# A change to a kernel

A Trainium2 kernel in Tile for eight cores. Each change is traced through the code before it is run; then its result is given, and at the end why.

## The inputs

From the reference program:

~~~python
D_MODEL = 1024
BATCH = 1
SEQ = 2048
DEPTH = 1
D_MIX = D_MODEL
D_LRU = D_MIX // 2
LRU_HEADS = 8
LRU_HEAD_DIM = D_LRU // LRU_HEADS
CONV_WIDTH = 4
LRU_C = 8.0
D_GLA = D_MIX - D_LRU
GLA_HEADS = 4
GLA_DV = D_GLA // GLA_HEADS
GLA_DK = GLA_DV // 2
GLA_GATE_RANK = 16
GLA_GATE_NORM = 16.0
GLA_CHUNK = 64
N_GROUPS = 4
EXPERTS_PER_GROUP = 8
N_EXPERTS = N_GROUPS * EXPERTS_PER_GROUP
TOP_K = 2
D_EXPERT = D_MODEL // 2
MOE_BLOCK = 256
D_IN_PROJ = 2 * D_LRU + 2 * GLA_HEADS * GLA_DK + 2 * D_GLA + GLA_GATE_RANK
EPS = 1e-6
kernel_name = "hybrid_rglru_gla_hmoe_adaln"
_drawn_inputs = setup_float32
def setup_float32(seed: int = 0) -> dict:
    key = jax.random.key(0)
    ks = jax.random.split(key, 32)
    f32 = jnp.float32
    L = DEPTH
    qk = GLA_HEADS * GLA_DK
    def nrm(k, shape, scale):
        return jax.random.normal(k, shape, f32) * scale
    a_c = jax.random.uniform(ks[14], (L, D_LRU), f32, 0.9, 0.999)
    a_base = a_c ** (1.0 / LRU_C)
    lru_lambda = jnp.log(a_base) - jnp.log1p(-a_base)
    return {
        "x": nrm(ks[0], (BATCH, SEQ, D_MODEL), 1.0),
        "c": nrm(ks[1], (BATCH, D_MODEL), 1.0),
        "w_ada": nrm(ks[2], (L, D_MODEL, 6 * D_MODEL), D_MODEL ** -0.5),
        "b_ada": nrm(ks[3], (L, 6 * D_MODEL), 0.02),
        "g_mix": 1.0 + nrm(ks[4], (L, D_MODEL), 0.1),
        "g_ffn": 1.0 + nrm(ks[5], (L, D_MODEL), 0.1),
        "g_final": 1.0 + nrm(ks[6], (D_MODEL,), 0.1),
        "w_in": nrm(ks[7], (L, D_MODEL, D_IN_PROJ), D_MODEL ** -0.5),
        "conv_w": nrm(ks[8], (L, CONV_WIDTH, D_LRU), CONV_WIDTH ** -0.5),
        "conv_b": nrm(ks[9], (L, D_LRU), 0.02),
        "lru_wr": nrm(ks[10], (L, LRU_HEADS, LRU_HEAD_DIM, LRU_HEAD_DIM), LRU_HEAD_DIM ** -0.5),
        "lru_br": nrm(ks[11], (L, D_LRU), 0.02),
        "lru_wi": nrm(ks[12], (L, LRU_HEADS, LRU_HEAD_DIM, LRU_HEAD_DIM), LRU_HEAD_DIM ** -0.5),
        "lru_bi": nrm(ks[13], (L, D_LRU), 0.02),
        "lru_lambda": lru_lambda,
        "gla_wa2": nrm(ks[15], (L, GLA_GATE_RANK, qk), GLA_GATE_RANK ** -0.5),
        "gla_ba": nrm(ks[16], (L, qk), 0.02),
        "gla_gnorm": 1.0 + nrm(ks[17], (L, GLA_DV), 0.1),
        "w_out": nrm(ks[18], (L, D_MIX, D_MODEL), D_MIX ** -0.5),
        "w_coarse": nrm(ks[19], (L, D_MODEL, N_GROUPS), D_MODEL ** -0.5),
        "b_coarse": nrm(ks[20], (L, N_GROUPS), 0.01),
        "w_fine": nrm(ks[21], (L, D_MODEL, N_EXPERTS), D_MODEL ** -0.5),
        "b_fine": nrm(ks[22], (L, N_EXPERTS), 0.01),
        "w_gate": nrm(ks[23], (L, N_EXPERTS, D_MODEL, D_EXPERT), D_MODEL ** -0.5),
        "w_up": nrm(ks[24], (L, N_EXPERTS, D_MODEL, D_EXPERT), D_MODEL ** -0.5),
        "w_down": nrm(ks[25], (L, N_EXPERTS, D_EXPERT, D_MODEL), D_EXPERT ** -0.5),
    }
def setup_float32(seed=0):
    import zlib
    import numpy as np
    out = dict(_drawn_inputs(seed))
    spreads = {}
    factors = {'lru_br': 7.129, 'lru_bi': 4.157, 'gla_ba': 7.774, 'b_coarse': 24.418, 'b_fine': 18.445}
    for name, (base, spread) in spreads.items():
        noise = np.random.default_rng([zlib.crc32(name.encode()), seed]).standard_normal(out[name].shape)
        drawn = base * np.exp(spread * noise) if base else spread * noise
        out[name] = __import__('jax').numpy.asarray(drawn.astype(out[name].dtype))
    for name, factor in factors.items():
        out[name] = (out[name] * factor).astype(out[name].dtype)
    return out
def setup_inputs():
    return {k: jnp.asarray(v).astype(jnp.bfloat16) for k, v in setup_float32(0).items()}
~~~

## The kernel

This version passes the check below. Parts that the changes do not touch are left out, as marked.

~~~python
import numpy as np
import ml_dtypes
from concourse import mybir
import concourse.bass as bass
import concourse.tile as tile
from concourse.replica_groups import get_cc_xor_peer_info
F32 = mybir.dt.float32
BF = mybir.dt.bfloat16
U32 = mybir.dt.uint32
I32 = mybir.dt.int32
ALL = ("core_a", "core_b", "hbm")
G = [list(range(8))]
OP = mybir.AluOpType
ACT = mybir.ActivationFunctionType
AX = mybir.AxisListType
EPS = 1e-6
# ... lines 17 to 19 left out
LNEXP = "natural_log_exp_and_others"
def input_shard_spec():
    return {"c": (None, ALL), "w_ada": (None, ALL, None)}
def kernel(tc, ins, outs):
    nc = tc.nc
    V, A, T, GP, SP = nc.vector, nc.scalar, nc.tensor, nc.gpsimd, nc.sync
    out = outs[0]
    ins = {k: v[(slice(None),) * len(v.shape)] for k, v in ins.items()}
    x = ins["x"][0]
    w_in = ins["w_in"][0].rearrange("(k p) f -> p k f", p=128)
    pid = nc.partition_id()
# ... lines 31 to 43 left out
    with ExitStack() as es:
        P = es.enter_context(tc.sbuf_pool(name="P", bufs=1))
        D = es.enter_context(tc.tile_pool(name="D", bufs=1, space=bass.MemoryType.DRAM))
        ePA = es.enter_context(ExitStack())
        PA = ePA.enter_context(tc.sbuf_pool(name="PA", bufs=1, side="right"))
        xt = PA.tile([128, 2, 1024], BF, name="xt")
        e1 = ePA.enter_context(ExitStack())
        P1 = e1.enter_context(tc.sbuf_pool(name="P1", bufs=1))
        mixin = PA.tile([128, 8, 256], BF, name="mixin")
        w_out = PA.tile([128, 8, 1024], BF, name="w_out")
        wr36 = PA.tile([128, 8, 36], BF, name="wr36")
        b36 = PA.tile([1, 36], BF, name="b36")
        bcall = PA.tile([128, 8, 1024], BF, name="bcall")
        bcs3 = [bcall[:, 2 * i:2 * i + 2].rearrange("p a b -> p (a b)").bitcast(F32) for i in range(3)]
        gt1bc, sh2bc, g2bc = bcs3
        ewin = ePA.enter_context(ExitStack())
        PW = ewin.enter_context(tc.sbuf_pool(name="PW", bufs=1, side="right"))
        e0 = e1.enter_context(ExitStack())
        hT = P1.tile([128, 8, 260], BF, name="hT")
        win = PW.tile([128, 8, 2576], BF, name="win")
        bdr = P1.tile([128, 4, 128], BF, name="bdr")
        bdi = P1.tile([128, 4, 128], BF, name="bdi")
        wa2 = P1.tile([16, 256], BF, name="wa2")
        vrow = P1.tile([128, 128], BF, name="vrow")
        P0 = e0.enter_context(tc.sbuf_pool(name="P0", bufs=1))
# ... lines 69 to 73 left out
        ident, trib, gmask = cb[:, 0:128], cb[:, 128:256], cb[:, 256:384]
# ... lines 75 to 83 left out
        SP.dma_start(out=ccol[:], in_=ins["c"].flatten().rearrange("(p o) -> p o", o=1))
        A.dma_start(out=cb[:], in_=cst_d[:, :])
        SP.dma_start(out=wada[:, 0:2048], in_=ins["w_ada"][0, :, 0:2048])
        SP.dma_start(out=xt[:, 0], in_=x[bass.ds(pid * 256, 128), :])
        A.dma_start(out=xh[:], in_=x[bass.ds(((pid + 7) % 8) * 256 + 252, 4), :])
        SP.dma_start(out=xt[:, 1], in_=x[bass.ds(pid * 256 + 128, 128), :])
# ... lines 90 to 95 stand in the diff
        ones = P.tile([128, 128], BF, name="ones")
        V.memset(ones[:], 1.0)
        segm = P.tile([128, 256], F32, name="segm")
        V.memset(segm[:], 1.0)
# ... lines 100 to 102 left out
        y_d = D.tile([2176, 1024], BF, name="y_d")
        h_d = D.tile([2048, 1024], BF, name="h_d")
        vec = P.tile([128, nvec], F32, name="vec")
        x1hi = P.tile([128, 2, 1024], BF, name="x1hi")
        x1lo = P.tile([128, 2, 1024], BF, name="x1lo")
        gt2bc = P.tile([128, 1024], F32, name="gt2bc")
        gfin = P.tile([128, 1024], BF, name="gfin")
# ... lines 110 to 117 left out
        def after(later, earlier, why):
            tc.add_manual_dep(later.ins, earlier.ins.name, mybir.DependencyInfo(mybir.DependencyClass.Sync, mybir.DependencyReason.DATA), reason=why)
            return later
        sp_last = []
        def spd(dep=None, **kw):
            d_ = SP.dma_start(**kw)
            if sp_last:
                tc.add_manual_dep(d_.ins, sp_last[-1].ins.name, mybir.DependencyInfo(mybir.DependencyClass.NoSync, mybir.DependencyReason.DATA), reason="order")
            if dep is not None:
                after(d_, dep, "pace")
            sp_last.append(d_)
            return d_
        def nosync(later, earlier):
            tc.add_manual_dep(later.ins, earlier.ins.name, mybir.DependencyInfo(mybir.DependencyClass.NoSync, mybir.DependencyReason.DATA), reason="order")
            return later
        def ln_(out, in_, prev, **kw):
            pre = A.preload_act_table_set(LNEXP)
            if prev is not None:
                nosync(pre, prev)
            return nosync(A.activation(out, in_, ACT.Ln, **kw), pre)
        def col(n, i=0, k=1):
            return vec[:, off[n] + i:off[n] + i + k]
        with ExitStack() as ep:
            ps = ep.enter_context(tc.psum_pool(name="ps1", bufs=1))
# ... lines 142 to 152 left out
            mall2 = P1.tile([128, 8, 32], F32, name="mall2")
            def mod_part(j0, j1, mall, w_, ps, tag):
                n = j1 - j0
                pm = ps.tile([128, n, 2], F32, name="pm", tag=tag)
                for j in range(n):
                    T.matmul(pm[:, j, :], lhsT=w_[:, j * 128:(j + 1) * 128], rhs=cs[:], start=True, stop=True)
                V.tensor_reduce(mpart[:, j0:j1], pm[:], axis=AX.X, op=OP.add)
                with tc.collective(replica_groups=G, shared_outs=[mall[:]], sems=1) as cc:
                    cc.remote_dma_broadcast_einops(mall[:], mpart[:, j0:j1], remote_sem=cc.sems[0], repeat="R p f -> S p R f")
                    cc.wait_inc(cc.sems[0], 16, acquire=[mall[:]])
                    return cc.last_trigger
# ... lines 164 to 166 left out
            ss = P0.tile([128, 3], F32, name="ss")
# ... lines 168 to 174 left out
            rs = P0.tile([128, 3], F32, name="rs")
# ... lines 176 to 207 left out
            hb = P1.tile([128, 8], F32, name="hb")
# ... lines 209 to 214 left out
            V.tensor_scalar(hT[:, :, 0:4], hh[:], tab[:, 8:9], None, op0=OP.mult)
            for k in range(8):
                src = pxs[k // 2][:, k % 2]
                if k % 2 == 0:
                    A.activation(hT[:, k, 4:260], src, ACT.Identity, scale=gsc1[:, k:k + 1], bias=mod[:, k:k + 1])
                else:
                    hlast = V.tensor_scalar(hT[:, k, 4:260], src, gsc1[:, k:k + 1], mod[:, k:k + 1], op0=OP.mult, op1=OP.add)
            nosync(V.tensor_scalar(sp[:], col("lru_lambda", 0, 4), 0.0, -1.0, op0=OP.min, op1=OP.mult), hlast)
            V.tensor_tensor(sp[:], sp[:], spa[:], op=OP.add)
# ... lines 224 to 230 stand in the diff
                    for bd, nm in ((bdr, "lru_wr"), (bdi, "lru_wi")):
# ... lines 232 to 239 stand in the diff
                spd(out=win[:, :, a_:b_], in_=w_in[:, :, a_:b_])
            GP.iota(iota[:], pattern=[[1, 256]], base=0, channel_multiplier=0, allow_small_or_imprecise_dtypes=True)
            GP.iota(iotap[:], pattern=[[0, 1]], base=0, channel_multiplier=1, allow_small_or_imprecise_dtypes=True)
        M = e1.enter_context(tc.sbuf_pool(name="M", bufs=1))
        with ExitStack() as ep:
            ps = ep.enter_context(tc.psum_pool(name="ps2", bufs=6))
            pacc = ep.enter_context(tc.psum_pool(name="pacc", bufs=1))
            def proj(c0, n, h0=4):
                p = ps.tile([128, 260], F32, name="pp", tag="t")
                for k in range(8):
                    T.matmul(p[0:n, 0:260 - h0], lhsT=win[:, k, c0:c0 + n], rhs=hT[:, k, h0:260], start=(k == 0), stop=(k == 7))
                return p
            tsum = M.tile([128, 4], F32, name="tsum")
            lxb = M.tile([128, 4, 260], BF, name="lxb")
            xcb = M.tile([128, 4, 256], BF, name="xcb")
            tr = M.tile([128, 4, 256], F32, name="tr")
            ti = M.tile([128, 4, 256], F32, name="ti")
            u = M.tile([128, 4, 256], F32, name="u")
            def lx_proj(t):
                p = proj(t * 128, 128, 0)
                V.tensor_copy(lxb[:, t], p[:])
            def lx_conv(t):
# ... lines 262 to 321 stand in the diff
            bl = M.tile([128, 2, 4], F32, name="bl")
            bc4 = bcum[:].rearrange("p j (n c) -> p j n c", c=64)
            V.tensor_copy(bl[:], bc4[:, :, :, 63:64].squeeze(3))
            bdif = M.tile([128, 2, 4, 64], F32, name="bdif")
            for j in range(2):
                V.tensor_tensor(bdif[:, j], bl[:, j].unsqueeze(2).to_broadcast([128, 4, 64]), bc4[:, j], op=OP.subtract)
            ekl = M.tile([128, 2, 256], F32, name="ekl")
            A.activation(ekl[:], bdif[:].rearrange("p j n c -> p j (n c)"), ACT.Exp, scale=1.0 / 16)
            dn = M.tile([128, 2, 4], F32, name="dn")
            A.activation(dn[:], bl[:], ACT.Exp, scale=1.0 / 16)
# ... lines 332 to 337 stand in the diff
                V.tensor_tensor(kk_[:, j], p[:, 0:256], ekl[:, j], op=OP.mult)
            kkm = M.tile([128, 2, 4, 128], BF, name="kkm")
            GP.memset(kkm[:], 0.0)
            for a in range(2):
                pk = ps.tile([128, 2, 2, 64], BF, name="pk", tag="t")
                for j in range(2):
# ... lines 344 to 349 stand in the diff
                A.activation(th[:, qq], th[:, qq], ACT.Ln, scale=-1.0, bias=1.0)
                V.tensor_tensor(e2[:, qq], e2[:, qq], th[:, qq], op=OP.subtract)
                A.activation(e2[:, qq], e2[:, qq], ACT.Exp, scale=0.5)
            pay = M.tile([128, 266], F32, name="pay")
            for j, p in enumerate((pk0, pk1)):
# ... lines 355 to 358 left out
            for n in range(4):
                a, hf = n // 2, (n % 2) * 64
# ... lines 361 to 364 left out
            for n in range(4):
                for j in range(2):
                    dst = st[:, n, j] if n < 3 else pay[:, j * 128:(j + 1) * 128]
                    if n == 0:
                        V.tensor_copy(dst, pkv[n % 2][:, (n // 2) * 2 + j])
                    else:
                        V.scalar_tensor_tensor(dst, st[:, n - 1, j], dn[:, j, n:n + 1], pkv[n % 2][:, (n // 2) * 2 + j], op0=OP.mult, op1=OP.add)
            for q in range(2):
                qq = slice(2 * q, 2 * q + 2)
                V.scalar_tensor_tensor(u[:, qq], u[:, qq], 0.5, e2[:, qq], op0=OP.mult, op1=OP.mult)
            hl = M.tile([128, 4, 256], F32, name="hl")
            lsum = M.tile([128, 4], F32, name="lsum")
            for t in range(4):
                V.tensor_tensor_scan(hl[:, t], aa[:, t], u[:, t], 0.0, op0=OP.mult, op1=OP.add)
# ... lines 379 to 391 stand in the diff
                cc.wait_inc(cc.sems[0], 16, acquire=[payall[:]])
                pay_trig = cc.last_trigger
            for i in range(4):
                spd(dep=pay_trig, out=y_d[i * 512:(i + 1) * 512, :].rearrange("(a p) d -> p a d", p=128), in_=zt[:].unsqueeze(1).to_broadcast([128, 4, 1024]))
            spd(out=y_d[2048:2176, :], in_=zt[:])
            spd(out=wr36[:, :, 0:4], in_=ins["w_coarse"][0].rearrange("(k p) f -> p k f", p=128))
            spd(out=wr36[:, :, 4:36], in_=ins["w_fine"][0].rearrange("(k p) f -> p k f", p=128))
            spd(out=b36[:, 0:4], in_=ins["b_coarse"])
            spd(out=b36[:, 4:36], in_=ins["b_fine"])
            spd(out=gfin[:], in_=ins["g_final"].unsqueeze(0).broadcast_to([128, 1024]))
            for n in range(1, 4):
                A.copy(Lb[:, :, n], st[:, n - 1])
# ... lines 404 to 416 left out
            gs = th
            gt_ = M.tile([128, 4, 256], F32, name="gt_")
# ... lines 419 to 428 left out
            for h in range(4):
                p = proj(2048 + h * 128, 128)
                gt_last = A.activation(gt_[:, h], p[:, 0:256], ACT.Tanh, scale=0.5)
                V.scalar_tensor_tensor(gs[:, h], gt_[:, h], 1.0, p[:, 0:256], op0=OP.add, op1=OP.mult)
            ewin.close()
            WT = es.enter_context(tc.sbuf_pool(name="WT", bufs=1, side="right", reuse_waits="tile"))
            def wtiles(pool, i):
                return tuple(pool.tile([128, 8, 512], BF, name=f"sw{m}{i}") for m in "gu") + (pool.tile([128, 4, 1024], BF, name=f"swd{i}"),)
            def load_static(i, which, dep=None):
                for q in which:
                    dst, src = sww[i][q], (wg_all, wu_all, wd_all)[q]
# ... lines 440 to 446 stand in the diff
            V.tensor_copy(mhl[:, 0], mod[:, 16:48])
            V.tensor_tensor(mhl[:, 1], mod[:, 16:48], mhl[:, 0], op=OP.subtract)
            for i, dst in enumerate((gt1bc, sh2bc, g2bc, gt2bc)):
                for hf in range(2):
                    p = ps.tile([128, 4, 128], F32, name="pbc", tag="t")
                    for j in range(4):
                        for q in range(2):
                            T.matmul(p[:, j], lhsT=mhl[:, q, i * 8 + hf * 4 + j:i * 8 + hf * 4 + j + 1].to_broadcast([128, 128]), rhs=ident,
                                     start=(q == 0), stop=(q == 1))
                    A.copy(dst[:, hf * 512:(hf + 1) * 512], p[:].rearrange("p j c -> p (j c)"))
# ... lines 457 to 472 left out
            for j in range(2):
                V.tensor_scalar(sin[:, j], payall[:, 0, j * 128:(j + 1) * 128], wts[:, 0, j:j + 1], None, op0=OP.mult)
                for r in range(1, 7):
                    dst = sin[:, j] if r < 6 else sinb[:, j]
                    V.scalar_tensor_tensor(dst, payall[:, r, j * 128:(j + 1) * 128], wts[:, r, j:j + 1], sin[:, j], op0=OP.mult, op1=OP.add)
            osq = M.tile([128, 4, 256], BF, name="osq")
            dsts = [po[h // 2][:].rearrange("p n c -> p (n c)")[:, (h % 2) * 256:(h % 2) * 256 + 256] for h in range(4)]
            for h in range(4):
                j = h // 2
                dst = dsts[h]
                for a in range(2):
                    T.matmul(dst[:, a * 128:(a + 1) * 128], lhsT=vt[:, a, h * 128:(h + 1) * 128], rhs=scm[:, a, h], start=True, stop=False)
                    for n in (2 * a, 2 * a + 1):
                        if n > 0:
# ... lines 487 to 505 stand in the diff
        rt = PB.tile([128, 2, 4], F32, name="rt")
        rall = PB.tile([128, 8, 8], F32, name="rall")
        sww[1].append(PB.tile([128, 4, 1024], BF, name="swd1"))
        sww += [wtiles(PB, i) for i in range(2, 4)]
        with ExitStack() as e2s:
            pw_ = e2s.enter_context(tc.psum_pool(name="pw", bufs=1))
            ps = e2s.enter_context(tc.psum_pool(name="ps3", bufs=4))
            C = e2s.enter_context(tc.sbuf_pool(name="C", bufs=1, side="right"))
            x1 = C.tile([128, 2, 1024], F32, name="x1")
            h2f = C.tile([128, 2, 1024], F32, name="h2f")
            h2hi = C.tile([128, 2, 1024], BF, name="h2hi")
            h2lo = C.tile([128, 2, 1024], BF, name="h2lo")
# ... lines 518 to 520 left out
            rs2 = C.tile([128, 2], F32, name="rs2")
            lg = C.tile([128, 2, 36], F32, name="lg")
            pw = [[pw_.tile([128, 512], F32, name=f"pw{a}{hf}") for hf in range(2)] for a in range(2)]
            def wout(a, hf, k0, k1):
                for k in range(k0, k1):
                    T.matmul(pw[a][hf][:], lhsT=mixin[:, k, a * 128:(a + 1) * 128], rhs=w_out[:, k, hf * 512:(hf + 1) * 512], start=(k == 0), stop=(k == 7))
            for a in range(2):
                for hf in range(2):
                    wout(a, hf, 0, 4)
            def half(a):
                for hf in range(2):
                    wout(a, hf, 4, 8)
                    sl = slice(hf * 512, (hf + 1) * 512)
                    V.tensor_tensor(x1[:, a, sl], pw[a][hf][:], gt1bc[:, sl], op=OP.mult)
# ... lines 535 to 542 stand in the diff
                    V.scalar_tensor_tensor(h2f[:, a, sl], x1[:, a, sl], rs2[:, a:a + 1], g2bc[:, sl], op0=OP.mult, op1=OP.mult)
                    V.tensor_tensor(h2f[:, a, sl], h2f[:, a, sl], sh2bc[:, sl], op=OP.add)
                    A.copy(h2hi[:, a, sl], h2f[:, a, sl])
            def send(cc, a):
# ... lines 547 to 553 stand in the diff
                        T.transpose(pt[:, k], src[:, a, k * 128:(k + 1) * 128], ident)
                    (V.tensor_copy if q else A.copy)(h2T[q][:], pt[:])
                pl = ps.tile([128, 36], F32, name="pl", tag="t")
                T.matmul(pl[:], lhsT=ones[0:1, :], rhs=b36[:], start=True, stop=False)
                for q in range(2):
                    for k in range(8):
                        T.matmul(pl[:], lhsT=h2T[q][:, k], rhs=wr36[:, k], start=False, stop=(k == 7 and q == 1))
                V.tensor_copy(lg[:, a], pl[:])
            cc = e2s.enter_context(tc.collective(replica_groups=G, shared_outs=[h_d[:], rall[:]], sems=3))
            half(0)
# ... lines 564 to 569 stand in the diff
            V.tensor_reduce(cm[:].squeeze(2), lg[:, :, 0:4], axis=AX.X, op=OP.max)
            ce = C.tile([128, 2, 4], F32, name="ce")
            V.tensor_tensor(ce[:], lg[:, :, 0:4], cm[:].to_broadcast([128, 2, 4]), op=OP.subtract)
# ... lines 573 to 575 left out
            A.activation(ce[:], ce[:], ACT.Exp)
            cs_ = C.tile([128, 2], F32, name="cs_")
            V.tensor_reduce(cs_[:], ce[:], axis=AX.X, op=OP.add)
# ... lines 579 to 588 left out
            V.tensor_tensor(dv[:].unsqueeze(2), mx[:, :, 1:2], mx[:, :, 0:1], op=OP.subtract)
            A.activation(dv[:], dv[:], ACT.Exp)
            den = C.tile([128, 2], F32, name="den")
            V.scalar_tensor_tensor(den[:], dv[:], 1.0, cs_[:], op0=OP.add, op1=OP.mult)
            V.reciprocal(rt[:, :, 2:3].squeeze(2), den[:])
            rt_last = V.tensor_tensor(rt[:, :, 3:4], rt[:, :, 2:3], dv[:].unsqueeze(2), op=OP.mult)
            cc.remote_dma_broadcast_einops(rall[:], rt[:].rearrange("p a f -> p (a f)"), remote_sem=cc.sems[2], repeat="R p f -> S p R f")
            cc.wait_inc(cc.sems[2], 16, acquire=[rall[:]])
            for a in range(2):
# ... lines 598 to 604 stand in the diff
            wk = e3s.enter_context(tc.sbuf_pool(name="wk", bufs=2))
# ... lines 606 to 613 stand in the diff
            thr = Q.tile([128, 8], F32, name="thr")
            vals = Q.tile([128, 2, 16, 4, 5], BF, name="vals")
            V.scalar_tensor_tensor(idv[:, 0], tab[:, 9:10].to_broadcast([128, 4]), 4.0, iota[:, 0:4], op0=OP.mult, op1=OP.add)
# ... lines 617 to 624 left out
            def keys(v, base):
# ... lines 626 to 630 left out
                rks = Q.tile(sh, F32, name=f"rks{v}")
# ... lines 632 to 634 left out
                pr = psm.tile(sh, F32, name="prk", tag="s")
                T.matmul(pr[:], lhsT=trib, rhs=mb[:], start=True, stop=False)
                for t in range(15):
                    T.matmul(pr[:, t + 1:16], lhsT=ones[:], rhs=mb[:, t:t + 1].to_broadcast([128, 15 - t, 4]), start=False, stop=(t == 14))
# ... lines 639 to 642 left out
                V.tensor_tensor(vals[:, v, :, :, 3], m1[:], vals[:, v, :, :, 2], op=OP.subtract)
                V.scalar_tensor_tensor(rks[:], pr[:], 1.0, mb[:], op0=OP.add, op1=OP.mult)
                if base is None:
                    V.tensor_scalar(rks[:], rks[:], -1.0, None, op0=OP.add)
# ... lines 647 to 653 stand in the diff
                for t in range(16):
                    V.tensor_scalar(eqs[:, t], iota[:, s * 128:(s + 1) * 128], rks[:, t, i:i + 1], None, op0=OP.is_equal)
                for t in range(16):
                    T.matmul(p[:, 0:5], lhsT=eqs[:, t], rhs=vals[:, v, t, i, :], start=(t == 0), stop=(t == 15))
                l = Q.tile([128, 8], F32, name=f"lst{v}{i}{s}")
                gi = Q.tile([128, 1], U32, name=f"gi{v}{i}{s}")
                si = Q.tile([128, 1], U32, name=f"si{v}{i}{s}")
                V.tensor_copy(l[:, 0:5], p[:, 0:5])
                V.scalar_tensor_tensor(gi[:], l[:, 1:2], 128.0, l[:, 0:1], op0=OP.mult, op1=OP.add)
                V.scalar_tensor_tensor(l[:, 5:6], l[:, 4:5], -1.0, dummy[:], op0=OP.add, op1=OP.mult)
# ... lines 664 to 671 stand in the diff
                for k in range(8):
                    T.transpose(pt[:, k], lst[2][:, k * 128:(k + 1) * 128], ident)
                V.tensor_copy(xgT[:, :, s * 128:(s + 1) * 128], pt[:])
            silu_last = [None]
            def gate_up(xgT, n, wg, wu):
                nn = n * 128
                hid = wk.tile([128, 4, S2], BF, name="hid")
                fpb = 512 // nn
                for f0 in range(0, 4, fpb):
                    pg = pgu.tile([128, fpb, nn], F32, name="pg_", tag="pg")
# ... lines 682 to 707 left out
            def plan():
# ... lines 709 to 729 left out
                V.tensor_reduce(idv[:, 1], le[:], axis=AX.X, op=OP.add)
# ... lines 731 to 733 left out
                V.tensor_reduce(pe[:], le[:], axis=AX.X, op=OP.add)
                V.tensor_tensor(base[:], sid[:], pe[:], op=OP.subtract)
                V.tensor_scalar(base[:], base[:], float(S2), float(S1), op0=OP.mult, op1=OP.add)
            def pair(r, rko):
                xgT = wk.tile([128, 8, S2], BF, name="xgT")
# ... lines 739 to 746 stand in the diff
            rko = None
            rnd = {}
            for i in range(4):
                if i == 0:
# ... lines 751 to 758 stand in the diff
                    rnd[0] = pair(0, rko)
                if i + 1 < 4:
                    xts[i + 1] = wk.tile([128, 8, S2], BF, name="xgT")
                    trans(ls[i + 1], xts[i + 1], 0)
# ... lines 763 to 765 left out
                down(ls[i], 0, hid, sww[i][2])
# ... lines 767 to 771 left out
                trans(rnd[1][1][s], rnd[1][0], s)
            for s in range(2):
                down(rnd[0][1][s], s, hid, sww[0][2])
# ... lines 775 to 782 stand in the diff
                    load_dyn(r)
                    xgT, lst = pair(r, rko)
                    for s in range(2):
                        trans(lst[s], xgT, s)
                    hid = gate_up(xgT, 2, sww[r][0], sww[r][1])
                    for s in range(2):
                        down(lst[s], s, hid, sww[r][2])
        ePB.close()
# ... lines 791 to 824 stand in the diff
                        n = 0
                        if a == 0:
# ... lines 827 to 836 stand in the diff
~~~

## The check

Each version is built for the chip and then run in the instruction-level simulator with its race detector on. The run must end, and the outputs must be finite and agree with the reference within bounds. A version can fail by a data race, a semaphore race, a deadlock, NaN or inf, wrong values, a read of memory that it has not written, or a refusal by the build. The simulator fills memory that was never written with NaN and refuses most reads of bytes that still belong to an earlier tile. Tile gives a tile its slot at its first write; tiles of one tag take their slots in the order in which the code first writes them, while other ready work may be reordered; a deadlock over slots is found when the kernel is built.

## Change 1, to the kernel above

~~~diff
--- before.py
+++ after.py
@@ -90,6 +90,8 @@
         for n, k in names[:8]:
             GP.dma_start(out=vrow[off[n]:off[n] + k, :], in_=ins[n].flatten().rearrange("(a p) -> a p", p=128))
         A.dma_start(out=tab[:], in_=table_d[bass.ds(pid, 1), :].broadcast_to([128, 16]))
+        SP.dma_start(out=win[:, :, 2560:2576], in_=w_in[:, :, 2560:2576])
+        SP.dma_start(out=wa2[:], in_=ins["gla_wa2"][0])
         SP.dma_start(out=win[:, :, 0:256], in_=w_in[:, :, 0:256])
         for n, k in names[8:]:
             GP.dma_start(out=vrow[off[n]:off[n] + k, :], in_=ins[n].flatten().rearrange("(a p) -> a p", p=128))
@@ -224,7 +226,7 @@
             V.tensor_scalar(s4[:], sp[:], -4.0, None, op0=OP.mult)
             nosync(V.tensor_scalar(hb[:], col("lru_br", 0, 8), 0.5, None, op0=OP.mult), hlast)
             first = True
-            for a_, b_ in [(256, 512), (2560, 2576), (1280, 1536), (1536, 2048)]:
+            for a_, b_ in [(256, 512), (1280, 1536), (1536, 2048)]:
                 spd(dep=trig1 if first else None, out=win[:, :, a_:b_], in_=w_in[:, :, a_:b_])
                 first = False
                 if a_ == 256:
@@ -232,8 +234,6 @@
                         src = ins[nm][0].rearrange("(t h) i j -> h i t j", h=2)
                         spd(out=bd[0:64, :, 0:64], in_=src[0])
                         spd(out=bd[64:128, :, 64:128], in_=src[1])
-                if a_ == 2560:
-                    spd(out=wa2[:], in_=ins["gla_wa2"][0])
             wada2 = w_out[:, 0:4].rearrange("p k f -> p (k f)")
             spd(out=wada2, in_=ins["w_ada"][0, :, 2048:6144])
             for a_, b_ in [(1024, 1280), (512, 1024), (2048, 2560)]:
@@ -262,60 +262,35 @@
                 p = ps.tile([128, 256], F32, name="pcv", tag="t")
                 for kk in range(4):
                     T.matmul(p[:], lhsT=cdg[:, t, kk], rhs=lxb[:, t, 1 + kk:257 + kk], start=(kk == 0), stop=(kk == 3))
-                A.activation(xcb[:, t], p[:], ACT.Identity, bias=col("conv_b", t))
+                V.tensor_scalar(xcb[:, t], p[:], col("conv_b", t), None, op0=OP.add)
             def lx_gate(t):
                 pr = ps.tile([128, 2, 256], F32, name="pr", tag="t")
                 T.matmul(pr[:, 0], lhsT=bdr[:, t], rhs=xcb[:, t], start=True, stop=True)
                 T.matmul(pr[:, 1], lhsT=bdi[:, t], rhs=xcb[:, t], start=True, stop=True)
-                A.activation(tr[:, t], pr[:, 0], ACT.Tanh, scale=0.5, bias=hb[:, t:t + 1], accum_out=tsum[:, t:t + 1])
+                t_ = A.activation(tr[:, t], pr[:, 0], ACT.Tanh, scale=0.5, bias=hb[:, t:t + 1], accum_out=tsum[:, t:t + 1])
+                if t == 0:
+                    nosync(t_, ab_last)
                 A.activation(ti[:, t], pr[:, 1], ACT.Tanh, scale=0.5, bias=hb[:, 4 + t:5 + t])
                 V.tensor_scalar(tr[:, t], tr[:, t], 1.0, s4[:, t:t + 1], op0=OP.add, op1=OP.mult)
                 GP.tensor_scalar(ti[:, t], ti[:, t], 1.0, None, op0=OP.add)
                 GP.tensor_tensor(u[:, t], ti[:, t], xcb[:, t], op=OP.mult)
-            lx_proj(0)
-            lx_proj(1)
-            lx_conv(0)
-            lx_proj(2)
-            lx_conv(1)
-            lx_gate(0)
-            lx_proj(3)
-            lx_conv(2)
-            lx_gate(1)
             p = proj(2560, 16)
             glr = M.tile([16, 256], BF, name="glr")
             V.tensor_copy(glr[:], p[0:16, 0:256])
-            lx_conv(3)
-            lx_gate(2)
-            pk0 = proj(1280, 128)
-            lx_gate(3)
-            aa = M.tile([128, 4, 256], F32, name="aa")
-            th = M.tile([128, 4, 256], F32, name="th")
-            e2 = M.tile([128, 4, 256], F32, name="e2")
-            for q in range(2):
-                qq = slice(2 * q, 2 * q + 2)
-                A.activation(aa[:, qq], tr[:, qq], ACT.Exp)
-                th_last = A.activation(th[:, qq], tr[:, qq], ACT.Tanh)
             ab = M.tile([128, 2, 256], F32, name="ab")
             mn = M.tile([128, 2, 256], F32, name="mn")
             bcum = M.tile([128, 2, 256], F32, name="bcum")
+            nba = M.tile([128, 2], F32, name="nba")
+            V.tensor_scalar(nba[:], col("gla_ba", 0, 2), -1.0, None, op0=OP.mult)
             for j in range(2):
                 pg = ps.tile([128, 256], F32, name="pg", tag="t")
                 T.matmul(pg[:], lhsT=wa2[:, j * 128:(j + 1) * 128], rhs=glr[:], start=True, stop=True)
-                A.activation(ab[:, j], pg[:], ACT.Abs, bias=col("gla_ba", j))
                 V.tensor_scalar(mn[:, j], pg[:], col("gla_ba", j), 0.0, op0=OP.add, op1=OP.min)
-            pre = nosync(A.preload_act_table_set(LNEXP), th_last)
-            nosync(A.activation(ab[:], ab[:], ACT.Exp, scale=-1.0), pre)
-            A.activation(ab[:], ab[:], ACT.Ln, bias=1.0)
-            pk1 = proj(1408, 128)
-            vt = M.tile([128, 2, 512], BF, name="vt")
-            for a in range(2):
-                pv = ps.tile([128, 512], F32, name="pv", tag="t")
-                for k in range(8):
-                    T.matmul(pv[:], lhsT=hT[:, k, 4 + a * 128:132 + a * 128], rhs=win[:, k, 1536:2048], start=(k == 0), stop=(k == 7))
-                A.copy(vt[:, a], pv[:])
-            mod_part(16, 48, mall2, wada2, ps, "t")
-            for q in range(2):
-                spd(out=w_out[:, 4 * q:4 * q + 4], in_=ins["w_out"][0].rearrange("(k p) f -> p k f", p=128)[:, 4 * q:4 * q + 4])
+                V.scalar_tensor_tensor(ab[:, j], mn[:, j], 2.0, pg[:], op0=OP.mult, op1=OP.subtract)
+                A.activation(ab[:, j], ab[:, j], ACT.Exp, bias=nba[:, j:j + 1])
+            ab_last = A.activation(ab[:], ab[:], ACT.Ln, bias=1.0)
+            lx_proj(0)
+            lx_proj(1)
             V.tensor_tensor(mn[:], mn[:], ab[:], op=OP.subtract)
             for j in range(2):
                 V.tensor_tensor_scan(bcum[:, j], segm[:], mn[:, j], 0.0, op0=OP.mult, op1=OP.add)
@@ -332,6 +307,38 @@
             eb = M.tile([128, 2, 256], F32, name="eb")
             enb = M.tile([128, 2, 256], F32, name="enb")
             A.activation(enb[:], bcum[:], ACT.Exp, scale=-1.0 / 16)
+            bcs = M.tile([128, 2, 5], F32, name="bcs")
+            V.memset(bcs[:], 0.0)
+            for j in range(2):
+                V.tensor_tensor_scan(bcs[:, j, 1:5], ones[:, 0:4], bl[:, j], 0.0, op0=OP.mult, op1=OP.add)
+            dd = M.tile([128, 2, 5], F32, name="dd")
+            A.activation(dd[:], bcs[:], ACT.Exp, scale=1.0 / 16)
+            lx_conv(0)
+            lx_proj(2)
+            lx_conv(1)
+            lx_gate(0)
+            lx_proj(3)
+            lx_conv(2)
+            lx_gate(1)
+            lx_conv(3)
+            lx_gate(2)
+            pk0 = proj(1280, 128)
+            lx_gate(3)
+            aa = M.tile([128, 4, 256], F32, name="aa")
+            th = M.tile([128, 4, 256], F32, name="th")
+            e2 = M.tile([128, 4, 256], F32, name="e2")
+            for q in range(2):
+                qq = slice(2 * q, 2 * q + 2)
+                A.activation(aa[:, qq], tr[:, qq], ACT.Exp)
+                th_last = A.activation(th[:, qq], tr[:, qq], ACT.Tanh)
+            nosync(A.preload_act_table_set(LNEXP), th_last)
+            pk1 = proj(1408, 128)
+            vt = M.tile([128, 2, 512], BF, name="vt")
+            for a in range(2):
+                pv = ps.tile([128, 512], F32, name="pv", tag="t")
+                for k in range(8):
+                    T.matmul(pv[:], lhsT=hT[:, k, 4 + a * 128:132 + a * 128], rhs=win[:, k, 1536:2048], start=(k == 0), stop=(k == 7))
+                V.tensor_copy(vt[:, a], pv[:])
             kd = M.tile([128, 2, 256], BF, name="kd")
             kk_ = M.tile([128, 2, 256], BF, name="kk_")
             for j, p in enumerate((pk0, pk1)):
@@ -344,6 +351,9 @@
                     T.transpose(pk[:, j].rearrange("p q c -> p (q c)"), kk_[:, j, a * 128:(a + 1) * 128], ident)
                 dst = kkm[:, a].rearrange("p (j q) (b c) -> p j (q b) c", q=2, c=64)[:, :, 0:4:3, :]
                 V.tensor_copy(dst, pk[:])
+            mod_part(16, 48, mall2, wada2, ps, "t")
+            for q in range(2):
+                spd(out=w_out[:, 4 * q:4 * q + 4], in_=ins["w_out"][0].rearrange("(k p) f -> p k f", p=128)[:, 4 * q:4 * q + 4])
             for q in range(2):
                 qq = slice(2 * q, 2 * q + 2)
                 A.activation(e2[:, qq], th[:, qq], ACT.Ln, scale=-2.0, bias=1e-35)
@@ -379,13 +389,7 @@
             V.tensor_copy(pay[:, 262:266], hl[:, :, 255:256].squeeze(2))
             V.scalar_tensor_tensor(lsum[:], tsum[:], 256.0, s4[:], op0=OP.add, op1=OP.mult)
             A.activation(pay[:, 258:262], lsum[:], ACT.Exp)
-            bcs = M.tile([128, 2, 5], F32, name="bcs")
-            V.memset(bcs[:], 0.0)
-            for j in range(2):
-                V.tensor_tensor_scan(bcs[:, j, 1:5], ones[:, 0:4], bl[:, j], 0.0, op0=OP.mult, op1=OP.add)
-            dd = M.tile([128, 2, 5], F32, name="dd")
-            A.activation(dd[:], bcs[:], ACT.Exp, scale=1.0 / 16)
-            pay_last = V.tensor_copy(pay[:, 256:258], dd[:, :, 4:5].squeeze(2))
+            V.tensor_copy(pay[:, 256:258], dd[:, :, 4:5].squeeze(2))
             payall = M.tile([128, 8, 266], F32, name="payall")
             with tc.collective(replica_groups=G, shared_outs=[payall[:]], sems=1) as cc:
                 cc.remote_dma_broadcast_einops(payall[:], pay[:], remote_sem=cc.sems[0], repeat="R p f -> S p R f")
@@ -440,7 +444,7 @@
                     spd(dep=dep, out=dst[:], in_=src[:, bass.ds(pid * 4 + i, 1)].squeeze(1))
             sww = [wtiles(WT, 0), [WT.tile([128, 8, 512], BF, name=f"sw{m}1") for m in "gu"]]
             load_static(0, (0, 1, 2))
-            load_static(1, (0, 1))
+            GP.tensor_scalar(gs[:], gs[:], col("gla_gnorm"), 0.5, op0=OP.mult, op1=OP.mult)
             mod_sum(16, 48, mall2)
             V.scalar_tensor_tensor(mod[:, 32:40], mod[:, 32:40], 1.0, col("g_ffn", 0, 8), op0=OP.add, op1=OP.mult)
             mhl = M.tile([128, 2, 32], BF, name="mhl")
@@ -487,19 +491,20 @@
                             T.matmul(dst[:, n * 64:(n + 1) * 64], lhsT=Lb[:, j, n], rhs=qd[:, h, n * 64:(n + 1) * 64], start=False, stop=False)
                     T.matmul(dst[:, a * 128:(a + 1) * 128], lhsT=sinb[:, j], rhs=qdd[:, h, a * 128:(a + 1) * 128], start=False, stop=True)
                 A.activation(osq[:, h], dst, ACT.Square)
-            ro = gt_
+                V.tensor_tensor(gs[:, h], gs[:, h], dst, op=OP.mult)
             for t in range(4):
                 V.tensor_tensor_scan(hl[:, t], aa[:, t], u[:, t], hin[:, t:t + 1], op0=OP.mult, op1=OP.add)
                 V.tensor_tensor(mixin[:, t], hl[:, t], gy[:, t], op=OP.mult)
+            ro = gt_
             for h in range(4):
                 pq = ps.tile([128, 256], F32, name="pq", tag="t")
                 T.matmul(pq[:], lhsT=ones[:], rhs=osq[:, h], start=True, stop=True)
-                V.tensor_scalar(ro[:, h], pq[:], 1.0 / 128, EPS, op0=OP.mult, op1=OP.add)
-            ln_(ro[:], ro[:], gt_last)
-            A.activation(ro[:], ro[:], ACT.Exp, scale=-0.5)
-            V.scalar_tensor_tensor(gs[:], gs[:], 0.5, ro[:], op0=OP.mult, op1=OP.mult)
-            for h in range(4):
-                V.scalar_tensor_tensor(mixin[:, 4 + h], dsts[h], col("gla_gnorm"), gs[:, h], op0=OP.mult, op1=OP.mult)
+                if h == 0:
+                    ln_(ro[:, h], pq[:], gt_last, scale=1.0 / 128, bias=EPS)
+                else:
+                    A.activation(ro[:, h], pq[:], ACT.Ln, scale=1.0 / 128, bias=EPS)
+                A.activation(ro[:, h], ro[:, h], ACT.Exp, scale=-0.5)
+                V.tensor_tensor(mixin[:, 4 + h], gs[:, h], ro[:, h], op=OP.mult)
         e1.close()
         ePB = es.enter_context(ExitStack())
         PB = ePB.enter_context(tc.sbuf_pool(name="PB", bufs=1, reuse_waits="tile"))
@@ -535,8 +540,7 @@
                     V.tensor_tensor(x1[:, a, sl], x1[:, a, sl], xt[:, a, sl], op=OP.add)
                     A.activation(jk[:, sl], x1[:, a, sl], ACT.Square, accum_out=ss2[:, a, hf:hf + 1])
                 V.tensor_tensor(rs2[:, a:a + 1], ss2[:, a, 0:1], ss2[:, a, 1:2], op=OP.add)
-                V.tensor_scalar(rs2[:, a:a + 1], rs2[:, a:a + 1], 1.0 / 1024, EPS, op0=OP.mult, op1=OP.add)
-                A.activation(rs2[:, a:a + 1], rs2[:, a:a + 1], ACT.Ln)
+                A.activation(rs2[:, a:a + 1], rs2[:, a:a + 1], ACT.Ln, scale=1.0 / 1024, bias=EPS)
                 A.activation(rs2[:, a:a + 1], rs2[:, a:a + 1], ACT.Exp, scale=-0.5)
                 for hf in range(2):
                     sl = slice(hf * 512, (hf + 1) * 512)
@@ -547,7 +551,7 @@
                 cc.remote_dma_broadcast_einops(h_d[:].rearrange("(r a p) d -> a p r d", r=8, a=2)[a], h2hi[:, a],
                                                remote_sem=cc.sems[a], repeat="R p d -> S p R d")
             def route(a):
-                (GP if a == 0 else V).tensor_tensor(h2lo[:, a], h2f[:, a], h2hi[:, a], op=OP.subtract)
+                V.tensor_tensor(h2lo[:, a], h2f[:, a], h2hi[:, a], op=OP.subtract)
                 for q, src in enumerate((h2hi, h2lo)):
                     pt = ps.tile([128, 8, 128], BF, name="pt2", tag="t")
                     for k in range(8):
@@ -564,6 +568,7 @@
             send(cc, 0)
             half(1)
             send(cc, 1)
+            trig_h1 = cc.last_trigger
             route(0)
             route(1)
             cm = C.tile([128, 2, 1], F32, name="cm")
@@ -598,7 +603,7 @@
                 cc.wait_inc(cc.sems[a], 16, acquire=[h_d[:]])
             for a in range(2):
                 A.copy(x1hi[:, a], x1[:, a])
-                GP.tensor_tensor(x1lo[:, a], x1[:, a], x1hi[:, a], op=OP.subtract)
+                V.tensor_tensor(x1lo[:, a], x1[:, a], x1hi[:, a], op=OP.subtract)
         evs = [w_out, bcall]
         with ExitStack() as e3s:
             Q = e3s.enter_context(tc.sbuf_pool(name="Q", bufs=1))
@@ -606,8 +611,8 @@
             psm = e3s.enter_context(tc.psum_pool(name="psm", bufs=1))
             pgu = e3s.enter_context(tc.psum_pool(name="pgu", bufs=2))
             pd = e3s.enter_context(tc.psum_pool(name="pd", bufs=2))
-            load_static(1, (2,), rt_last)
-            load_static(2, (0, 1), rt_last)
+            load_static(1, (0, 1, 2), trig_h1)
+            load_static(2, (0,), trig_h1)
             idv = Q.tile([128, 2, 4], F32, name="idv")
             sid = Q.tile([128, 4], F32, name="sid")
             dummy = Q.tile([128, 1], F32, name="dummy")
@@ -647,7 +652,7 @@
                 else:
                     V.scalar_tensor_tensor(rks[:], rks[:], -1.0, base[:].unsqueeze(1).to_broadcast(sh), op0=OP.add, op1=OP.subtract)
                 return rks
-            gat = [None]
+            gat = [None, 0]
             def make_list(rks, v, i, s):
                 p = psm.tile([128, 8], F32, name="plist", tag="s")
                 eqs = wk.tile([128, 16, 128], BF, name="eqs")
@@ -664,8 +669,9 @@
                 V.tensor_tensor(l[:, 5:6], l[:, 5:6], l[:, 0:1], op=OP.add)
                 V.scalar_tensor_tensor(si[:], l[:, 1:2], 128.0, l[:, 5:6], op0=OP.mult, op1=OP.add)
                 V.tensor_tensor(l[:, 6:7], l[:, 2:3], l[:, 3:4], op=OP.add)
-                xg = wk.tile([128, 1024], BF, name="xg")
-                gat[0] = GP.indirect_dma_start(out=xg[:], out_offset=None, in_=h_d[:], in_offset=bass.IndirectOffsetOnAxis(ap=gi[:], axis=0))
+                xg = w_out[:, gat[1] % 8]
+                gat[1] += 1
+                gat[0] = GP.indirect_dma_start(out=xg, out_offset=None, in_=h_d[:], in_offset=bass.IndirectOffsetOnAxis(ap=gi[:], axis=0))
                 return l, si, xg
             def trans(lst, xgT, s):
                 pt = psm.tile([128, 8, 128], BF, name="pxg")
@@ -739,8 +745,8 @@
                 lst = [make_list(rko, 1, r, s) for s in range(2)]
                 return xgT, lst
             rks = keys(0, None)
-            ls = {0: make_list(rks, 0, 0, 0), 1: make_list(rks, 0, 1, 0)}
-            load_static(2, (2,), gat[0])
+            ls = {i: make_list(rks, 0, i, 0) for i in range(4)}
+            load_static(2, (1, 2), gat[0])
             load_static(3, (0, 1, 2), gat[0])
             plan()
             xts = {}
@@ -751,8 +757,6 @@
                     xts[0] = wk.tile([128, 8, S2], BF, name="xgT")
                     trans(ls[0], xts[0], 0)
                 hid = gate_up(xts[i], 1, sww[i][0], sww[i][1])
-                if i + 2 < 4:
-                    ls[i + 2] = make_list(rks, 0, i + 2, 0)
                 if i == 1:
                     rko = keys(1, base)
                 if i == 2:
@@ -775,8 +779,8 @@
             hid = gate_up(rnd[1][0], 2, sww[1][0], sww[1][1])
             for s in range(2):
                 down(rnd[1][1][s], s, hid, sww[1][2])
-            for a in range(2):
-                GP.memset(evs[a][:], 0.0)
+            for a in range(8):
+                A.copy(bcall[:, a], x1hi[:, 0])
             tv = nc.values_load(tot[0:1, 0:1], min_val=0, max_val=48)
             with tc.If(tv > 16):
                 for r in range(2, ROUNDS):
@@ -791,34 +795,38 @@
         with ExitStack() as e4s:
             Z = e4s.enter_context(tc.sbuf_pool(name="Z", bufs=1))
             ps = e4s.enter_context(tc.psum_pool(name="ps5", bufs=1))
-            rec = [Z.tile([128, 8, 1024], BF, name=f"rec{a}") for a in range(2)]
-            with tc.collective(replica_groups=G, shared_outs=[rec[0][:], rec[1][:]], sems=2) as cc:
-                for a in range(2):
-                    cc.remote_dma_broadcast_einops(rec[a][:], y_d[0:2048, :].rearrange("(s a p) d -> a s p d", s=8, a=2)[a],
+            rec = [Z.tile([64, 8, 1024], BF, name=f"rec{a}") for a in range(4)]
+            with tc.collective(replica_groups=G, shared_outs=[r_[:] for r_ in rec], sems=4) as cc:
+                for a in range(4):
+                    cc.remote_dma_broadcast_einops(rec[a][:], y_d[0:2048, :].rearrange("(s a p) d -> a s p d", s=8, a=4)[a],
                                                    remote_sem=cc.sems[a], rearrange="R S p d -> S p R d")
-                for a in range(2):
+                for a in range(4):
                     cc.wait_inc(cc.sems[a], 16, acquire=[rec[a][:]])
-            cg = e4s.enter_context(tc.collective(replica_groups=G, shared_outs=[evs[0][:], evs[1][:]], sems=2, stream="gather"))
-            outv = out[0].rearrange("(r a p) d -> a p r d", r=8, a=2)
-            for a in range(2):
-                ss = Z.tile([128, 2], F32, name=f"ss{a}")
-                pf = [ps.tile([128, 512], F32, name=f"pf{a}{h}") for h in range(2)]
-                junk = Z.tile([128, 512], F32, name=f"junk{a}")
+            cg = e4s.enter_context(tc.collective(replica_groups=G, shared_outs=[evs[0][:], evs[1][:]], sems=4, stream="gather"))
+            outv = out[0].rearrange("(r a p) d -> a p r d", r=8, a=4)
+            for a in range(4):
+                o_ = (a % 2) * 64
+                ss = Z.tile([64, 2], F32, name=f"ss{a}")
+                pf = [ps.tile([64, 512], F32, name=f"pf{a}{h}") for h in range(2)]
+                junk = Z.tile([64, 512], F32, name=f"junk{a}")
                 for hf in range(2):
                     p = pf[hf]
                     for src in (x1hi, x1lo):
-                        T.matmul(p[:], lhsT=ident, rhs=src[:, a, hf * 512:(hf + 1) * 512], start=(src is x1hi), stop=False)
+                        T.matmul(p[:], lhsT=ident[:, o_:o_ + 64], rhs=src[:, a // 2, hf * 512:(hf + 1) * 512], start=(src is x1hi), stop=False)
                     for r in range(8):
-                        T.matmul(p[:], lhsT=ident, rhs=rec[a][:, r, hf * 512:(hf + 1) * 512], start=False, stop=(r == 7))
-                    A.activation(junk[:], p[:], ACT.Square, accum_out=ss[:, hf:hf + 1])
-                rs = Z.tile([128, 1], F32, name=f"rs{a}")
+                        T.matmul(p[:], lhsT=ident[0:64, 0:64], rhs=rec[a][:, r, hf * 512:(hf + 1) * 512], start=False, stop=(r == 7))
+                    sq_ = A.activation(junk[:], p[:], ACT.Square, accum_out=ss[:, hf:hf + 1])
+                rs = Z.tile([64, 1], F32, name=f"rs{a}")
                 V.tensor_tensor(rs[:], ss[:, 0:1], ss[:, 1:2], op=OP.add)
-                V.tensor_scalar(rs[:], rs[:], 1.0 / 1024, EPS, op0=OP.mult, op1=OP.add)
-                ln_(rs[:], rs[:], silu_last[0] if a == 0 else None)
+                if a == 0:
+                    ln_(rs[:], rs[:], silu_last[0], scale=1.0 / 1024, bias=EPS)
+                else:
+                    A.activation(rs[:], rs[:], ACT.Ln, scale=1.0 / 1024, bias=EPS)
                 A.activation(rs[:], rs[:], ACT.Exp, scale=-0.5)
-                fin = Z.tile([128, 1024], BF, name=f"fin{a}")
+                fin = Z.tile([64, 1024], BF, name=f"fin{a}")
                 for hf in range(2):
-                    V.scalar_tensor_tensor(fin[:, hf * 512:(hf + 1) * 512], pf[hf][:], rs[:], gfin[:, hf * 512:(hf + 1) * 512], op0=OP.mult, op1=OP.mult)
+                    V.scalar_tensor_tensor(fin[:, hf * 512:(hf + 1) * 512], pf[hf][:], rs[:], gfin[0:64, hf * 512:(hf + 1) * 512], op0=OP.mult, op1=OP.mult)
+                dst = evs[a // 2][o_:o_ + 64]
                 for arm in tc.SwitchCoreId([mybir.EngineType.Pool]):
                     r = arm.logical % 8
                     if r == 0:
@@ -827,10 +835,10 @@
                             cg.wait_entry_barrier(synchronizes=[evs[0][:], evs[1][:]])
                         for q in range(1, 8):
                             n += bin(get_cc_xor_peer_info(arm.logical + q, q, node_id_4=arm.node_id_4).peer_dma_mask).count("1")
-                        cg.wait_inc(cg.sems[a], n, acquire=[evs[a][:]])
+                        cg.wait_inc(cg.sems[a], n, acquire=[dst])
                     else:
                         peer = get_cc_xor_peer_info(arm.logical, r, node_id_4=arm.node_id_4)
-                        cg.remote_dma(evs[a][:, r], fin[:], remote_sem=cg.sems[a], pid=peer.peer_pid, routing_id=peer.peer_routing_id,
+                        cg.remote_dma(dst[:, r], fin[:], remote_sem=cg.sems[a], pid=peer.peer_pid, routing_id=peer.peer_routing_id,
                                       dma_engine_mask=peer.peer_dma_mask)
                 SP.dma_start(out=outv[a][:, 0], in_=fin[:])
-                SP.dma_start(out=outv[a][:, 1:8], in_=evs[a][:, 1:8])
+                SP.dma_start(out=outv[a][:, 1:8], in_=dst[:, 1:8])
~~~

### Trace

1. Hunks in order.
 - `win[:, :, 2560:2576]` and `wa2` load early on SP and leave the `spd` chain.
 - `lx_conv` evacuates on V; `lx_gate(0)` gets an order edge after `ab_last`.
 - The GLA gate moves ahead of the LRU work, with a new `nba` in place of Abs; `bcs` and `dd` move up; `vt` evacuates on V.
 - `mod_part` and the `w_out` load move below the `kkm` copies.
 - `pay_last` is dropped; `load_static(1, (0, 1))` moves later.
 - `gs` is pre-scaled on GP and multiplied by `dst` per head; Ln reads `pq` directly per head.
 - `rs2` uses Ln with scale and bias; `h2lo` and `x1lo` move to V.
 - Static loads pace on `trig_h1`.
 - `xg` becomes `w_out[:, gat[1] % 8]`; four lists are built up front; the `evs` memsets become copies into `bcall`.
 - The tail runs in four 64-row parts: `rec`, `pf`, `fin`, 4+4 semaphores.

2. Early loads. `wa2` (P1) and `win` (PW) are allocated above the new lines. Columns 2560:2576 are disjoint from every other `win` load printed, and the old loads of the same bytes are removed. `proj(2560, 16)` reads them afterwards through tracked tiles.

3. Gate algebra. `mn = min(pg+ba, 0)`, then `ab = 2*mn - pg`, then Exp with bias `-ba`. For z = 3 this gives exp(0-3); for z = -3 it gives exp(-6+3) = exp(-3). Both equal exp(-|z|), so Ln(1+.) and `mn - ab` still form log-sigmoid. The `scalar_tensor_tensor` has one PSUM input (`pg`) and one SBUF input (`mn`), within the one-PSUM-tensor limit for VectorE in the Trainium skill's PSUM page. `nba` is written before the loop reads it.

4. Does the edge `nosync(t_, ab_last)` make a cycle? `ab_last` needs `pg`, which needs `glr`, `wa2` and `hT`; none comes from `lx_gate`. The name is assigned before the first `lx_gate(0)` call. No cycle.

5. PSUM tag "t", 6 slots. First writes run: glr, pg, pg, lx0, lx1, conv0; then lx2 takes the glr slot, which `V.tensor_copy(glr)` freed. In the middle, `pk0` is held, then pr3, `pk1`, pv, pv. The held pair waits for `kk_`, which needs `ekl`; that needs only `bcum`, computed already. The pair is visited again at line 354, after the two `pk` tiles and `pm`; with two held, four slots serve those, and each is consumed by a copy or reduce. `pm` needs `wada2`, whose load does not wait on anything later in the tag. No slot cycle.

6. `mod_part` moved. Its matmuls read `wada2 = w_out[:, 0:4]`; the `spd` loads of `w_out` still follow it in code, so the write-after-read order is kept by tile tracking. Its collective still precedes the payload collective on every core.

7. `bcs`, `dd`, `pay`. `bl` is written before `bcs`; `ones[:, 0:4]` was set at the start. `dd` precedes the copy into `pay[:, 256:258]`. No printed line reads `pay_last` after the change.

8. `gs`. The `gt_` loop writes all four heads; then GP scales by `gla_gnorm*0.5` per partition. GP touches only SBUF. Then `gs*dst`, then `*ro`, equals the former product. `ro` aliases `gt_`, whose last printed reader is the `gs` loop. Square on A and the multiply on V read the same PSUM bank; Tile serializes two engines on one bank. The next head's `start=True` clears only bits of finished groups. Ln of `pq/128 + EPS` is the same value as before; a non-unit bias already appears in passing code (`bias=1e-35`).

9. `trig_h1` is taken after `send(cc, 1)`. It depends on `h2hi`, not on any SP DMA queued after it. `sww[1][2]` is appended before `load_static(1, (0, 1, 2), ...)`, and `gate_up(... sww[1])` comes later. Loads for 2 are split (0) and (1, 2), covering all three once.

10. `xg` ring. Lists 0 to 3 use slots 0, 1, 2, 3; the two `pair` calls before the conditional use 4 to 7; round 2 wraps to 0, 1, whose transposes are already in program order before. The shape is [128, 1024] and `trans` slices its second dimension, as before. The last earlier reads of `w_out` are the `wout` matmuls; those are tile accesses, so the gather waits for them.

11. Is removing the memsets unsafe? Lines `SP.dma_start(out=outv[a][:, 1:8], in_=dst[:, 1:8])` run on every core, while only the arm `r == 0` receives. So other cores output whatever `evs` holds. `w_out` has gathered finite rows in all eight slots (and weights before that); `bcall` is filled by eight copies of `x1hi[:, 0]`. Nothing there is unwritten.

12. Could a peer write core 0's `evs` before core 0's transposes or copies finish? `shared_outs=[evs[0][:], evs[1][:]]` and `wait_entry_barrier(synchronizes=...)` still name both whole tiles, and the earlier reads, gathers (in the conditional too) and copies are accesses to those tiles, all earlier in the code.

13. Tail arithmetic. Row index = a*64 + p, and `x1hi[:, a // 2]` with `ident[:, o_:o_ + 64]`: a = 0 gives rows 0–63; a = 1 gives o_ = 64, rows 64–127; a = 3 gives rows 192–255. `y_d` and `out` use a=4, p=64 alike. Matmuls: K=128, M=64, then K=64, M=64 into [64, 512]; all start at partition 0, so there are no distinct row tiles. `start` is only on the first of ten, `stop` on r = 7.

14. PSUM: eight `pf` names, each 2 KiB, is exactly 8 banks; the psm, pgu and pd pools closed with `e3s`. It fits with nothing over.

15. SBUF: Z goes to 4*16 + 4*2 + 4*2 = 80 KiB. Live beside it: PA about 41 KiB, WT 40 KiB, the printed part of P about 16 KiB; near 177 KiB of about 208, with left-out P tiles unknown but apparently small.

16. Semaphores. Each part has its own `cg.sems[a]`, a from 0 to 3, `sems=4`; n is the per-peer mask count, one transfer per sender per part, so the count carries over. `rec` waits 16 on four separate semaphores. `acquire=[dst]` names a half of a shared output; the remote writes `dst[:, r]` for r 1 to 7 fall inside that half, and the following SP read covers the same bytes. Whether the builder wants the exact shared AP is not shown; `fin` and `dst` otherwise match at [64, 1024].

17. Weighing. No printed line gives a certain fault. The riskiest new access is gathering into `w_out` and later receiving into it; the whole-tile `shared_outs` and the collective's entry barrier close it. Residual risk lies in the half-tile `acquire` and the exactly full PSUM. The version is expected to pass.

Verdict before the run: it passes the check (chance of passing: 79 in 100).

### Result

The version passed the check.

## Why change 1 passed

A near version produced NaN or inf:

~~~text
concourse.bass_interp.WorkerFailure: Worker process crashed during simulation: 2 (exit code 1), 3 (exit code 1), 4 (exit code 1), 5 (exit code 1), 6 (exit code 1), 8 (exit code 1)
Worker 2 raised bass_rust.NonfiniteError: bcall_119 has 192 nan elements, 0.04185267857142857%
(The other workers' errors are in this exception's `raised`, and on stderr.)
~~~

From that version to this one:

~~~diff
--- before.py
+++ after.py
@@ -55,5 +55,4 @@
         b36 = PA.tile([1, 36], BF, name="b36")
         bcall = PA.tile([128, 8, 1024], BF, name="bcall")
-        GP.memset(bcall[:, 6:8], 0.0)
         bcs3 = [bcall[:, 2 * i:2 * i + 2].rearrange("p a b -> p (a b)").bitcast(F32) for i in range(3)]
         gt1bc, sh2bc, g2bc = bcs3
@@ -781,4 +780,6 @@
             for s in range(2):
                 down(rnd[1][1][s], s, hid, sww[1][2])
+            for a in range(8):
+                A.copy(bcall[:, a], x1hi[:, 0])
             tv = nc.values_load(tot[0:1, 0:1], min_val=0, max_val=48)
             with tc.If(tv > 16):
~~~

Only the arm `if r == 0` receives into `evs`. The last line, `SP.dma_start(out=outv[a][:, 1:8], in_=dst[:, 1:8])`, runs on every core, so the other cores store whatever their own `evs` holds.

For `w_out` that is finite bf16 gathered rows. `bcall` is different: `bcs3` views its slots 0 to 5 through `.bitcast(F32)`, and read back as bf16 the low halves of fp32 values can be NaN patterns. The kernel before the change cleared both with `GP.memset(evs[a][:], 0.0)`. Here `A.copy(bcall[:, a], x1hi[:, 0])` for eight slots overwrites the fp32 bytes and also slots 6 and 7, which no earlier printed line of this version writes.

The near version zeroed only `bcall[:, 6:8]` and had no copies. Its message gives 192 NaN as 0.04185% of the elements, so the checked read has 458752 = 64 × 7 × 1024 elements, exactly one `dst[:, 1:8]`. 192 is 3 × 64, likely three columns repeated on 64 partitions, as the broadcast vectors would give. The rule comes from the code and the message: stored bytes must be finite in the dtype that reads them.

On a chip. No chip run of this version is shown, and a pass in the simulator leaves that open.

The trace in hindsight. The forecast was right. Step 11 decided it: it saw that non-receiving cores store stale `evs` and cited the eight copies. It asked only whether bytes were unwritten, though; the fp32 view in `bcs3`, which can make written bytes NaN as bf16, went unnamed, and step 17 ranked `w_out` as the riskiest access instead.

Recounted: 80 KiB for Z, eight `pf` banks, ten matmuls per group and the slots 0 to 7 all hold.

The pass settles, for the builder and simulator, the half-tile `acquire=[dst]` and the exactly full PSUM. Steps 5 and 15 rested partly on left-out lines.

To carry over. When a change removes the clearing of a buffer that every core stores but only one core receives into, check what each byte last held and in which dtype: fp32 data read as bf16 can be NaN even though it was written.
